# A change to a kernel

A Trainium2 kernel in raw Bass. Each change is traced through the code before it is run; then its result is given, and at the end why.

## The inputs

From the reference program:

~~~python
D_MODEL = 1024
BATCH = 1
SEQ = 256
DEPTH = 2
CHUNK = 64
Q_BLOCK = 128
PLE_DIM = 256
MLA_HEADS = 16
MLA_Q_LORA = D_MODEL // 2
MLA_KV_LORA = D_MODEL // 4
MLA_NOPE = 128
MLA_ROPE = 64
MLA_V = 128
ROPE_THETA = 10000.0
GLA_HEADS = 4
GLA_QK = D_MODEL // 2
GLA_VD = D_MODEL
GLA_DK = GLA_QK // GLA_HEADS
GLA_DV = GLA_VD // GLA_HEADS
GLA_GATE_RANK = 16
GLA_TAU = 16.0
D_FF = 2816
CONV_W = 3
N_MLA = (DEPTH + 1) // 2
N_GLA = DEPTH // 2
DN_ALPHA = (2 * DEPTH) ** 0.25
DN_BETA = (8 * DEPTH) ** -0.25
EPS = 1e-5
NEG_INF = -1e30
N_META = 16
N_A = DEPTH // 2
N_B = DEPTH - N_A
N_HEADS = 8
HEAD_DIM = D_MODEL // N_HEADS
CONV_WIDTH = 3
BLOCK = 128
PAD = (-N_META) % BLOCK
LN_EPS = 1e-5
DEEPNORM_ALPHA = (2 * DEPTH) ** 0.25
DEEPNORM_BETA = (8 * DEPTH) ** -0.25
NEG_INF_2 = -1e30
_drawn_inputs = setup_inputs
def setup_inputs(seed=0):
    out = dict(first_inputs(seed))
    for name, value in second_inputs(seed + 1).items():
        if name != "x":
            out[name + "_2"] = value
    return out
def setup_inputs(seed=0):
    import zlib
    import numpy as np
    out = dict(_drawn_inputs(seed))
    spreads = {}
    factors = {'mla_q_norm': 8.0,
     'mla_kv_norm': 8.0,
     'mla_w_uk': 2.784,
     'gla_b_a': 5.992,
     'gla_o_norm': 33.534,
     'ln1_g': 3.667,
     'ln1_b': 3.928,
     'ln2_g': 3.893,
     'ln2_b': 3.982,
     'ffn_conv_b': 8.0,
     'ple_b_gate': 54.844,
     'f_bias_2': 60.552}
    for name, (base, spread) in spreads.items():
        noise = np.random.default_rng([zlib.crc32(name.encode()), seed]).standard_normal(out[name].shape)
        drawn = base * np.exp(spread * noise) if base else spread * noise
        out[name] = __import__('jax').numpy.asarray(drawn.astype(out[name].dtype))
    for name, factor in factors.items():
        out[name] = (out[name] * factor).astype(out[name].dtype)
    return out
~~~

## The kernel

This version passes the check below. Parts that the changes do not touch are left out, as marked.

~~~python
from contextlib import ExitStack
import numpy as np
import concourse.bass as bass
from concourse import mybir
F32 = mybir.dt.float32
F32R = mybir.dt.float32r
I32 = mybir.dt.int32
ALU = mybir.AluOpType
ACT = mybir.ActivationFunctionType
AX_X = mybir.AxisListType.X
P = 128
D = 1024
KD = D // P
SEQ = 256
META = 16
T = META + SEQ
TOK = slice(META, T)
FF = 2816
NF = FF // P
UNIT = 8 * P
BANKS = 4
# ... lines 22 to 24 left out
ALPHA = 4 ** 0.25
EPS = 1e-5
NEG = -1e30
MLA_SCALE = 192 ** -0.5
ATT_SCALE = 128 ** -0.5
GLA_SCALE = 128 ** -0.5
GLA_TAU = 16.0
# ... lines 32 to 42 left out
BASE = {}
UNITS = 0
for _name, _n in PHASES:
    BASE[_name] = UNITS
    UNITS += _n
LN = {"mla": 0, "ffn0": 1, "gla": 2, "ffn1": 3, "ffn2": 4, "conv": 5, "ffn3": 6, "ffn4": 7, "att": 8, "ffn5": 9}
X_SPLIT = {}
for _i, _s in enumerate(["init", "ln0", "ln1", "ple0", "ln2", "ln3", "ple1", "ln4", "ln5", "ln6", "ln7", "ln8"]):
    X_SPLIT[_s] = 8 * _i
H_SPLIT = {}
_c = 0
for _s, _n in (("mla", 16), ("ffn0", NF), ("gla", 8), ("ffn1", NF), ("ffn2", NF), ("conv", 8),
               ("ffn3", NF), ("ffn4", NF), ("att", 8), ("ffn5", NF)):
# ... lines 56 to 61 stand in the diff
NPAR = 0
for _name, _n in VECS:
    COL[_name] = NPAR
    NPAR += _n
CONSTS = [("ident", P), ("suffix", P), ("swap", P), ("chunk_of", 2), ("inv_freq", 1), ("rope_sign", 1), ("one16", 1)]
CCOL = {}
# ... lines 68 to 72 left out
    return slice(0, T) if f in (2, 3) else TOK
def build(nc, stream, xT, metaT, pT, pos, params, consts, causal, wa2, out):
    ctx = ExitStack()
    with ctx:
        def sb(name, shape, dt=F32):
            return ctx.enter_context(nc.sbuf_tensor(name, shape, dt))
        def sem(name):
            return ctx.enter_context(nc.semaphore(name))
        raw_at = -(-nc.sbuf_base // 32) * 32
        raw = sb("raw", [P, SLOTS, UNIT])
        w_hi = sb("w_hi", [P, SLOTS, UNIT], F32R)
        w_lo = nc.alloc_sbuf_tensor_at("w_lo", [P, SLOTS, UNIT], F32R, offset=raw_at)
        x = sb("x", [P, KD, T])
# ... lines 86 to 93 stand in the diff
        tmp = sb("tmp", [P, 3072])
        mu = sb("mu", [P, T])
        var = sb("var", [P, T])
        acc1 = sb("acc1", [P, T])
# ... lines 98 to 101 left out
        cols = sb("cols", [P, 60])
# ... lines 103 to 105 left out
        ps = ctx.enter_context(nc.psum_tensor("ps", [P, 8, 512], F32))
# ... lines 107 to 113 left out
        ident = con[:, CCOL["ident"]:CCOL["ident"] + P]
# ... lines 115 to 124 left out
        vm = view(work, 4096, 2, 1024)
# ... lines 126 to 138 left out
        k_sh = view(work, 0, 8, T)
        v_sh = view(work, 2176, 3, 1024)
        neg_c = view(work, 5248, T)
        cum_c = view(work, 5520, T)
# ... lines 143 to 150 left out
        a_q = view(yf, 0, 8, SEQ)
# ... lines 152 to 163 left out
        sm_m = view(tmp, 1408, 2, 384)
        pt_m = view(tmp, 2176, 2, 384)
# ... lines 166 to 174 left out
        mask_a = view(tmp, 544, 416)
        sm_a = view(tmp, 960, 2, 416)
        pt_a = view(tmp, 1792, 2, 384)
        ptm_a = view(tmp, 2560, 2, SEQ)
        cq_col = view(cols, 44, 2, 8)
        w_landed = [sem(f"w_landed{i}") for i in range(SLOTS)]
        w_hi_ready = sem("w_hi_ready")
        w_lo_ready = sem("w_lo_ready")
        unit_done = sem("unit_done")
        in_x, in_meta, in_pos, in_par, in_con, in_p, in_causal, in_wa2, out_done = (
            sem(n) for n in ("in_x", "in_meta", "in_pos", "in_par", "in_con", "in_p", "in_causal", "in_wa2", "out_done"))
        zeroed = sem("zeroed")
        x_hi_ready = sem("x_hi_ready")
        x_split = sem("x_split")
        meta_split = sem("meta_split")
        h_hi_ready = sem("h_hi_ready")
        h_split = sem("h_split")
# ... lines 192 to 194 left out
        y_ready = sem("y_ready")
# ... lines 196 to 223 left out
        scores = sem("scores")
        maxed = sem("maxed")
        exped = sem("exped")
        probs = sem("probs")
        turned = sem("turned")
        turned_sb = sem("turned_sb")
        mixed = sem("mixed")
# ... lines 231 to 270 left out
        ks_copied = sem("ks_copied")
        vT_copied = sem("vT_copied")
        vt_turned = sem("vt_turned")
        vs_copied = sem("vs_copied")
# ... lines 275 to 280 stand in the diff
        cols_of = {name: slice(0, T) if name in ("ffn2", "conv", "ffn3") else TOK for name in LN}
        def each_unit(phase, body, n=None, first=0):
            n = n or dict(PHASES)[phase]
            base = BASE[phase] + first
            for i in range(n):
                body(base + i, (base + i) % BANKS, i, i // 2, i % BANKS)
# ... lines 287 to 303 left out
        def _(act):
# ... lines 305 to 308 left out
            def hi_next(u):
                hi(u + AHEAD)
            steps = [0]
            def link(ins):
                steps[0] += 1
                ins.then_inc(act_step, 1)
                act.wait_ge(act_step, steps[0])
            def squares(k, tiles, cols):
                for n in tiles:
                    act.wait_ge(y_ready, KD * k + n + 1)
                    nc.scalar.activation(sq[:, n, cols], y[:, n, cols], ACT.Square).then_inc(sq_ready, 1)
            cell = [0]
            def spare(func):
                at = cell[0]
# ... lines 323 to 341 left out
            def exponentials(a, w0, w1, sm):
                at = 4 * (a % 2)
                act.wait_ge(maxed, a + 1)
                for b, part in ((0, slice(0, w0)), (1, slice(w0, w0 + w1))):
# ... lines 346 to 352 stand in the diff
                    if 0 < t <= n_heads:
                        a = first + t - 1
                        act.wait_ge(turned, a + 1)
# ... lines 356 to 364 stand in the diff
                        nc.scalar.activation(h_hi[:, h_base + t - 2, TOK], ps[:, a % 2, 0:SEQ], ACT.Copy).then_inc(h_hi_ready, 1)
            def ffn(f):
                cw = ffn_cols(f)
                n_cols = cw.stop - cw.start
                conv = f in CONV_FFNS
                def up(u, slot, i, j, r):
                    jb = r // 2
                    if conv:
                        act.wait_ge(unit_done, u + 1)
                        tap, done = ((f_tg, gate_tap), (f_tu, up_tap))[r % 2]
                        nc.scalar.activation(tap[:, jb, 0:n_cols], ps[:, slot, 0:n_cols], ACT.Identity,
                                             scale=par[:, bass.ds(COL["conv_w"] + (3 * f + 2) * 2 * NF + i, 1)],
                                             bias=par[:, bass.ds(COL["conv_b"] + f * 2 * NF + i, 1)]).then_inc(done, 1)
                        hi_next(u)
                        if r % 2 == 0:
                            act.wait_ge(gate_conv, f * NF + j + 1)
                            nc.scalar.activation(f_act[:, jb, 0:n_cols], f_tg[:, jb, 0:n_cols],
                                                 ACT.Gelu_apprx_tanh).then_inc(gated, 1)
                    else:
                        hi_next(u)
                        if r % 2 == 0:
                            act.wait_ge(unit_done, u + 1)
                            nc.scalar.activation(f_act[:, jb, 0:n_cols], ps[:, slot, 0:n_cols], ACT.Silu).then_inc(gated, 1)
                    if r % 2 == 1:
                        act.wait_ge(h_ready, f * NF + j + 1)
                        nc.scalar.activation(h_hi[:, bass.ds(j, 1), cw], f_h[:, jb:jb + 1, 0:n_cols],
                                             ACT.Copy).then_inc(h_hi_ready, 1)
# ... lines 392 to 426 left out
            def plain(phase, k, cw, per=1):
                early = 3 if per == 1 else 0
                for i in range(early):
                    hi_next(BASE[phase] + i)
                for i in range(dict(PHASES)[phase]):
                    if i >= early:
                        hi_next(BASE[phase] + i)
                    if i % per == per - 1:
                        squares(k, [i // per], cw)
# ... lines 436 to 467 left out
            for half in range(2):
                warm(ACT.Exp)
                for phase, n, what in (("mla_qn", 4, "qn"), ("mla_qr", 2, "qr"), ("mla_kn", 2, "kn"), ("mla_v", 2, "v")):
# ... lines 471 to 473 left out
                    for i in range(n):
# ... lines 475 to 477 left out
                        if what == "qn":
                            nc.scalar.activation(qn[:, 2 * i:2 * i + 2, :].rearrange("p a b -> p (a b)"), ps[:, slot, :],
                                                 ACT.Copy).then_inc(q_copied, 1)
                        elif what == "qr":
                            nc.scalar.activation(qr_raw[:, 2 * i:2 * i + 2, :].rearrange("p a b -> p (a b)"),
                                                 ps[:, slot, :], ACT.Copy).then_inc(qr_copied, 1)
                        elif what == "kn":
                            for b, bank in enumerate((slot, 6 + i)):
                                nc.scalar.activation(
                                    kn[:, 4 * i + 2 * b:4 * i + 2 * b + 2, :].rearrange("p a b -> p (a b)"),
                                    ps[:, bank, :], ACT.Copy).then_inc(k_copied, 1)
                        else:
                            for m, bank in enumerate((slot, 6 + i)):
# ... lines 491 to 497 stand in the diff
            ffn(0)
            projected(0, 0)
            layer_norm(LN["ffn0"], TOK)
# ... lines 501 to 504 left out
            act.wait_ge(unit_done, u + 1)
# ... lines 506 to 530 left out
            nc.scalar.activation(g_dec.rearrange("p a b -> p (a b)"), ps[:, 4, 0:16], ACT.Exp,
                                 scale=1.0 / GLA_TAU).then_inc(dec_ready, 1)
# ... lines 533 to 599 left out
            for n in range(8):
                u = BASE["kv_v"] + n
                act.wait_ge(unit_done, u + 1)
                if n >= 2:
                    act.wait_ge(vt_turned, n - 1)
                nc.scalar.activation(vT[:, n % 2, :], ps[:, u % BANKS, 0:T], ACT.Copy).then_inc(vT_copied, 1)
                hi_next(u)
            u = BASE["kv_f"]
            act.wait_ge(unit_done, u + 1)
            nc.scalar.activation(f_z[0:8, :], ps[0:8, u % BANKS, 0:T], ACT.Identity, bias=pcol("f_bias")[0:8, :]).then_inc(f_logit, 1)
            link(nc.scalar.activation(f_t[0:8, :], ps[0:8, u % BANKS, 0:T], ACT.Abs, bias=pcol("f_bias")[0:8, :]))
# ... lines 611 to 629 stand in the diff
        @block.gpsimd
        def _(pool):
            steps = [0]
            def sums(k, tiles, cw):
                for n in range(1, tiles):
                    pool.wait_ge(y_ready, KD * k + n + 1)
                    pool.wait_ge(sq_ready, KD * k + n + 1)
                    last = n == tiles - 1
                    for acc, src in ((acc1, y), (acc2, sq)):
                        first = src[:, 0, cw] if n == 1 else acc[:, cw]
# ... lines 640 to 653 left out
        def _(dve):
# ... lines 655 to 659 left out
            def lo_next(u):
                lo(u + AHEAD)
            steps = [0]
            def link(*ins):
                steps[0] += 1
                ins[-1].then_inc(dve_step, 1)
                dve.wait_ge(dve_step, steps[0])
            def residual(k, n, bank, cw):
                nc.vector.scalar_tensor_tensor(y[:, n, cw], x[:, n, cw], ALPHA, ps[:, bank, 0:cw.stop - cw.start],
                                               ALU.mult, ALU.add).then_inc(y_ready, 1)
            def layer_norm(k, cw, split):
# ... lines 671 to 683 left out
                for n in range(KD + 1):
# ... lines 685 to 689 left out
                    if n >= 1 and k < 9:
                        m = n - 1
                        dve.wait_ge(x_hi_ready, X_SPLIT[split] + m + 1)
                        nc.vector.tensor_tensor(a_lo[:, m, cw], x[:, m, cw], a_hi[:, m, cw].bitcast(F32),
                                                ALU.subtract).then_inc(x_split, 1)
            def masked(t, first, w0, w1, sm, mask, mla):
                a = first + t
                at, bank = 4 * (a % 2), 4 + a % 2
                dve.wait_ge(scores, a + 1)
                if t >= 2:
                    dve.wait_ge(turned, a - 1)
                if mla:
                    link(nc.vector.scalar_tensor_tensor(sm[:, a % 2, :], ps[:, bank, 0:w0 + w1], MLA_SCALE, mask,
# ... lines 703 to 711 stand in the diff
                                        negate=True).then_inc(maxed, 1)
            def attention(first, n_heads, h_base, h_tile, w0, w1, sm, mask, mla):
                for t in range(1, n_heads + 3):
# ... lines 715 to 732 stand in the diff
                conv = f in CONV_FFNS
                base = H_SPLIT[f"ffn{f}"]
                def taps(t, jb, slot, i, dve_count):
                    w = COL["conv_w"] + 3 * f * 2 * NF
                    nc.vector.scalar_tensor_tensor(t[:, jb, 1:SEQ], ps[:, slot, 0:SEQ - 1],
                                                   par[:, bass.ds(w + 2 * NF + i, 1)], t[:, jb, 1:SEQ],
                                                   ALU.mult, ALU.add).then_inc(tapped, 1)
# ... lines 740 to 742 left out
                def up(u, slot, i, j, r):
# ... lines 744 to 752 left out
                    if conv:
# ... lines 754 to 756 left out
                        dve.wait_ge(up_conv, f * NF + j + 1)
                        nc.vector.tensor_tensor(f_h[:, jb, 0:n_cols], f_tu[:, jb, 0:n_cols], f_act[:, jb, 0:n_cols],
                                                ALU.mult).then_inc(h_ready, 1)
                    else:
                        dve.wait_ge(unit_done, u + 1)
                        nc.vector.scalar_tensor_tensor(f_h[:, jb, 0:n_cols], ps[:, slot, 0:n_cols], 0.5,
                                                       f_act[:, jb, 0:n_cols], ALU.mult, ALU.mult).then_inc(h_ready, 1)
                    lo_next(u)
                    dve.wait_ge(h_hi_ready, base + j + 1)
                    nc.vector.tensor_tensor(h_lo[:, bass.ds(j, 1), cw], f_h[:, jb:jb + 1, 0:n_cols],
# ... lines 767 to 773 stand in the diff
                    last = BASE[f"down{f}"] + 11 * half + 10
                    each_unit(f"down{f}", down, 10, 11 * half)
                    for n in range(4):
                        if n < 3:
                            dve.wait_ge(down_tile, 6 * f + 3 * half + n + 1)
                        else:
# ... lines 780 to 785 stand in the diff
                u = BASE[f"gate{l}"]
                for n in range(KD):
                    dve.wait_ge(sig_ready, KD * l + n + 1)
                    link(nc.vector.tensor_tensor(f_act[:, n % 2, 0:SEQ], f_act[:, n % 2, 0:SEQ], pp[:, n, :], ALU.mult))
                    nc.vector.tensor_tensor(x[:, n, TOK], x[:, n, TOK], f_act[:, n % 2, 0:SEQ], ALU.add).then_inc(px_ready, 1)
                    if n < KD - 1:
                        lo_next(u + n)
                    for m in ([n - 1] if 0 < n < KD - 1 else [n - 1, n] if n else []):
                        dve.wait_ge(x_hi_ready, X_SPLIT[f"ple{l}"] + m + 1)
                        nc.vector.tensor_tensor(b_lo[:, m, TOK], x[:, m, TOK], b_hi[:, m, TOK].bitcast(F32),
                                                ALU.subtract).then_inc(x_split, 1)
# ... lines 797 to 802 stand in the diff
            def split_p(l):
                for n in range(2):
                    dve.wait_ge(p_hi, 2 * l + n + 1)
                    nc.vector.tensor_tensor(b_lo[:, n, TOK], p_raw[:, n, :], b_hi[:, n, TOK].bitcast(F32),
                                            ALU.subtract).then_inc(p_split, 1)
            def plain(phase, k, cw, per=1):
                n_units = dict(PHASES)[phase]
                early = 3 if per == 1 else 0
                for i in range(early):
                    lo_next(BASE[phase] + i)
                for i in range(n_units):
                    u = BASE[phase] + i
                    if i % per == per - 1:
                        dve.wait_ge(unit_done, u + 1)
                        residual(k, i // per, (u - per + 1) % BANKS, cw)
                        for back in reversed(range(per)):
                            if i - back >= early:
                                lo_next(u - back)
# ... lines 821 to 974 left out
            for n in range(8):
# ... lines 976 to 987 left out
                dve.wait_ge(unit_done, u + 3)
                nc.vector.tensor_tensor(f_h[:, nb, :], ps[:, (u + 2) % BANKS, 0:T], f_tu[:, nb, :], ALU.mult).then_inc(hc_ready, 1)
                lo_next(u + 2)
                dve.wait_ge(h_hi_ready, H_SPLIT["conv"] + n + 1)
                nc.vector.tensor_tensor(h_lo[:, n, :], f_h[:, nb, :], h_hi[:, n, :].bitcast(F32),
                                        ALU.subtract).then_inc(h_split, 1)
            plain("conv_out", LN["conv"], slice(0, T))
# ... lines 995 to 1000 stand in the diff
                lo_next(BASE["kv_v"] + n)
                if n > 0:
                    values(n - 1)
            values(7)
            lo_next(BASE["kv_f"])
            dve.wait_ge(f_ln, 1)
            dve.wait_ge(f_logit, 1)
            nc.vector.memset(f_one[0:8, :], 1.0)
            link(nc.vector.scalar_tensor_tensor(f_z[0:8, :], f_z[0:8, :], 0.0, f_t[0:8, :], ALU.min, ALU.subtract))
            link(nc.vector.tensor_tensor_scan(cum_c[0:8, :], f_one[0:8, :], f_z[0:8, :], 0.0, ALU.mult, ALU.add))
# ... lines 1011 to 1026 stand in the diff
        @block.tensor
        def _(pe):
            def three(dst, wh, wl, xh, xl, first, last):
                nc.tensor.matmul(dst, wh, xh, start=first, stop=False, skip_group_check=True)
                nc.tensor.matmul(dst, wh, xl, start=False, stop=False, skip_group_check=True)
                return nc.tensor.matmul(dst, wl, xh, start=False, stop=last, skip_group_check=True)
            def tile(u, t):
                return w_hi[:, u % SLOTS, t * P:(t + 1) * P], w_lo[:, u % SLOTS, t * P:(t + 1) * P]
            def keep_busy(n, bank=5):
                for _ in range(n):
                    nc.tensor.matmul(ps[:, bank, 0:P], ones[:, :], ones[:, :], start=True, stop=True, skip_group_check=True)
            def whole(cw, src_hi, src_lo, shift=0):
                def body(u, slot, i, j, r):
                    pe.wait_ge(w_lo_ready, u + 1)
                    for k in range(KD):
                        ins = three(ps[:, (slot + shift) % BANKS, 0:cw.stop - cw.start], *tile(u, k), src_hi[:, k, cw], src_lo[:, k, cw],
                                    k == 0, k == KD - 1)
                    ins.then_inc(unit_done, 1)
                return body
            def opening(phase, cw, src_hi, src_lo, split, count, n_units):
                base = BASE[phase]
                pe.wait_ge(w_lo_ready, base + n_units)
                for k in range(KD):
                    pe.wait_ge(split, count + k + 1)
                    for u in range(base, base + n_units):
                        ins = three(ps[:, u % BANKS, 0:cw.stop - cw.start], *tile(u, k), src_hi[:, k, cw],
                                    src_lo[:, k, cw], k == 0, k == KD - 1)
                        if k == KD - 1:
                            ins.then_inc(unit_done, 1)
            def stream_product(phase, cw, src_hi, src_lo, x_stage, n_units=3):
                opening(phase, cw, src_hi, src_lo, x_split, X_SPLIT[x_stage], n_units)
                each_unit(phase, whole(cw, src_hi, src_lo), dict(PHASES)[phase] - n_units, n_units)
            def stats(k, cw, pooled, busy=24):
                n_cols = cw.stop - cw.start
                pe.wait_ge(sums_ready, 2 * k + 2)
                for bank, acc in ((6, acc1), (7, acc2)):
                    nc.tensor.matmul(ps[:, bank, 0:n_cols], ones[:, :], acc[:, cw], start=True, stop=False, skip_group_check=True)
                for n in range(pooled, KD):
                    for bank, src, ready in ((6, y, y_ready), (7, sq, sq_ready)):
                        pe.wait_ge(ready, KD * k + n + 1)
                        ins = nc.tensor.matmul(ps[:, bank, 0:n_cols], ones[:, :], src[:, n, cw], start=False,
# ... lines 1068 to 1078 stand in the diff
                        pe.wait_ge(w_lo_ready, u + 1)
                        if half == 0:
                            pe.wait_ge(h_split, base + 2 * i + 4)
                        for kk in range(2):
# ... lines 1083 to 1086 left out
                        ins.then_inc(unit_done, 1)
# ... lines 1088 to 1104 left out
            def project(l, i):
# ... lines 1106 to 1111 left out
                for q in range(4):
                    dst = ps[:, 4 + q // 2, (q % 2) * SEQ:(q % 2 + 1) * SEQ]
                    for k in range(2):
                        ins = three(dst, *tile(u, 2 * q + k), b_hi[:, k, TOK], b_lo[:, k, TOK], k == 0, k == 1)
                ins.then_inc(unit_done, 1)
            def wide(phase, cw, k, h_count):
                opening(phase, cw, h_hi, h_lo, h_split, h_count - KD, 4)
                for i in range(4, 8):
                    u = BASE[phase] + i
# ... lines 1121 to 1140 stand in the diff
                    if t + 2 < n_heads:
                        pe.wait_ge(maxed, a + 1)
# ... lines 1143 to 1162 stand in the diff
            stream_product("mla_in", TOK, a_hi, a_lo, "init", 1)
            for n in range(6):
                at = 0 if n < 4 else SEQ
                pe.wait_ge(c_copied, 2 * n + 2)
                ins = nc.tensor.matmul(ps[:, 6, at:at + SEQ], ones[:, :], c_sq[:, n, :], start=n in (0, 4), stop=n in (3, 5),
                                       skip_group_check=True)
# ... lines 1169 to 1173 left out
            for half in range(2):
# ... lines 1175 to 1200 left out
                for i in range(2):
                    u = BASE[f"mla_kn{half}"] + i
                    pe.wait_ge(w_lo_ready, u + 1)
                    for q in range(4):
                        bank = u % BANKS if q < 2 else 6 + i
# ... lines 1206 to 1209 left out
                def mla_scores(t, bank):
                    for b, at, width in ((0, 0, P), (1, P, SEQ)):
                        block_q = slice(b * P, (b + 1) * P)
                        dst = ps[:, bank, at:at + width]
                        nc.tensor.matmul(dst, qn[:, t, block_q], kn[:, t, 0:width], start=True, stop=False,
                                         skip_group_check=True)
                        ins = nc.tensor.matmul(dst, qr[:, t // 2, block_q], krm[:, t % 2, 0:width], start=False, stop=True,
                                               skip_group_check=True)
# ... lines 1218 to 1221 left out
                for t in range(2):
                    mla_scores(t, 4 + t).then_inc(scores, 1)
                for i in range(2):
                    u = BASE[f"mla_v{half}"] + i
                    pe.wait_ge(w_lo_ready, u + 1)
                    for m in range(2):
                        tokens = slice(META + m * P, META + (m + 1) * P)
                        for k in range(2):
                            w = slice(512 * k, 512 * k + 512)
                            ins = three(ps[:, u % BANKS if m == 0 else 6 + i, :], b_hi[:, 4 + k, tokens], b_lo[:, 4 + k, tokens],
# ... lines 1232 to 1241 stand in the diff
                pe.wait_ge(w_lo_ready, u + 1)
                for k in range(8):
                    ins = three(ps[:, (slot - second) % BANKS, 0:SEQ], *tile(u, k), h_hi[:, 8 * second + k, TOK],
                                h_lo[:, 8 * second + k, TOK], second == 0 and k == 0, second == 1 and k == 7)
                ins.then_inc(unit_done, 1)
# ... lines 1247 to 1364 left out
                    turn_values(n - 1)
            u = BASE["kv_f"]
            whole(slice(0, T), a_hi, a_lo)(u, u % BANKS, 0, 0, 0)
            turn_values(7)
# ... lines 1369 to 1401 stand in the diff
    k, n = w.shape
    return w.reshape(k // P, P, n // P, P).transpose(2, 0, 1, 3)
def _units(tiles):
# ... lines 1405 to 1410 left out
def _mla_units(i):
# ... lines 1412 to 1416 left out
    for half in (slice(0, 8), slice(8, 16)):
        wide = slice(half.start * P, half.stop * P)
# ... lines 1419 to 1428 left out
def _stream(i):
    yield from _mla_units(i)
    for l in range(2):
        up = i["ffn_w_up"][l]
# ... lines 1433 to 1489 left out
    first = np.where(np.arange(META + P)[None, :] <= META + q, 0.0, NEG)
# ... lines 1491 to 1496 left out
    consts, causal = _constants()
# ... lines 1498 to 1518 left out
~~~

## The check

Each version is built for the chip and then run in the instruction-level simulator with its race detector on. The run must end, and the outputs must be finite and agree with the reference within bounds. A version can fail by a data race, a semaphore race, a deadlock, NaN or inf, wrong values, a read of memory that it has not written, or a refusal by the build. The simulator fills memory that was never written with NaN and refuses most reads of bytes that still belong to an earlier tile.

## Change 1, to the kernel above

~~~diff
--- before.py
+++ after.py
@@ -56,6 +56,8 @@
     H_SPLIT[_s] = _c
     _c += _n
 CONV_FFNS = (0, 1)
+ATT_Q_BANK = (0, 1, 2, 0, 1, 0, 1, 0)
+ATT_O_BANK = {4: 4, 5: 5, 6: 2, 7: 3}
 VECS = [("q_norm", 4), ("kv_norm", 2), ("o_norm", 8), ("ln_g", 10 * 8), ("ln_b", 10 * 8),
         ("conv_w", 2 * 3 * 2 * NF), ("conv_b", 2 * 2 * NF), ("ple_b", 2 * 8), ("sconv_w", 3 * 8), ("f_bias", 1)]
 COL = {}
@@ -86,8 +88,10 @@
         y = sb("y", [P, KD, T])
         a_hi = sb("a_hi", [P, KD, T], F32R)
         a_lo = sb("a_lo", [P, KD, T], F32R)
+        b_at = -(-nc.sbuf_base // 32) * 32
         b_hi = sb("b_hi", [P, KD, T], F32R)
         b_lo = sb("b_lo", [P, KD, T], F32R)
+        mask_c = nc.alloc_sbuf_tensor_at("mask_c", [P, 8, 416], F32, offset=b_at)
         h_hi = sb("h_hi", [P, NF, T], F32R)
         h_lo = sb("h_lo", [P, NF, T], F32R)
         work = sb("work", [P, 8192])
@@ -275,6 +279,9 @@
         f_logit = sem("f_logit")
         f_ln = sem("f_ln")
         c_ready = sem("c_ready")
+        v_zeroed = sem("v_zeroed")
+        c_spread = sem("c_spread")
+        mask_ready = sem("mask_ready")
         cq_ready = sem("cq_ready")
         cq_copied = sem("cq_copied")
         aq_copied = sem("aq_copied")
@@ -346,7 +353,7 @@
                     nc.scalar.activation(sm[:, a % 2, part], sm[:, a % 2, part], ACT.Exp,
                                          bias=cols[:, at + b:at + b + 1],
                                          accum_out=cols[:, at + 2 + b:at + 3 + b]).then_inc(exped, 1)
-            def attention(first, n_heads, h_base, w0, w1, sm, pt, ptm):
+            def attention(first, n_heads, h_base, w0, w1, sm, pt):
                 for t in range(n_heads + 2):
                     if 2 <= t < n_heads:
                         exponentials(first + t, w0, w1, sm)
@@ -356,9 +363,6 @@
                         if a - first >= 2:
                             act.wait_ge(mixed, a - 1)
                         nc.scalar.activation(pt[:, a % 2, :], ps[:, 6 + a % 2, 0:384], ACT.Copy).then_inc(turned_sb, 1)
-                        if ptm is not None:
-                            nc.scalar.activation(ptm[0:META, a % 2, :], ps[0:META, 2 + a % 2, 0:SEQ],
-                                                 ACT.Copy).then_inc(turned_sb, 1)
                     if t >= 2:
                         a = first + t - 2
                         act.wait_ge(mixed, a + 1)
@@ -491,7 +495,7 @@
                                 nc.scalar.activation(vm[:, m, 512 * i:512 * i + 512], ps[:, bank, :],
                                                      ACT.Copy).then_inc(v_copied, 1)
                         hi_next(u)
-                attention(8 * half, 8, 8 * half, 128, 256, sm_m, pt_m, None)
+                attention(8 * half, 8, 8 * half, 128, 256, sm_m, pt_m)
             plain("mla_o", LN["mla"], TOK, 2)
             layer_norm(LN["mla"], TOK)
             load_p(0)
@@ -611,19 +615,39 @@
             hi_next(u)
             link(nc.scalar.activation(f_t[0:8, :], f_t[0:8, :], ACT.Exp, scale=-1.0))
             nc.scalar.activation(f_t[0:8, :], f_t[0:8, :], ACT.Ln, bias=1.0).then_inc(f_ln, 1)
+            act.dma_start(mask_a, causal).then_inc(in_causal, 16)
             ffn(4)
             layer_norm(LN["ffn4"], TOK)
             warm(ACT.Exp)
-            act.dma_start(mask_a, causal).then_inc(in_causal, 16)
-            for n in range(8):
+            def query(n):
                 u = BASE["att_q"] + n
                 act.wait_ge(unit_done, u + 1)
-                nc.scalar.activation(a_q[:, n, :], ps[:, u % BANKS, 0:SEQ], ACT.Copy, scale=ATT_SCALE).then_inc(aq_copied, 1)
+                nc.scalar.activation(a_q[:, n, :], ps[:, ATT_Q_BANK[n], 0:SEQ], ACT.Copy, scale=ATT_SCALE).then_inc(aq_copied, 1)
                 hi_next(u)
-            for t in range(2):
-                exponentials(16 + t, 144, 272, sm_a)
-            attention(16, 8, 0, 144, 272, sm_a, pt_a, ptm_a)
-            plain("att_o", LN["att"], TOK)
+            for n in range(3):
+                query(n)
+            for i in range(-2, 9):
+                a = 16 + i
+                if 0 <= i < 8:
+                    act.wait_ge(turned, a + 1)
+                    if i >= 2:
+                        act.wait_ge(mixed, a - 1)
+                    nc.scalar.activation(pt_a[:, a % 2, :], ps[:, 6 + a % 2, 0:384], ACT.Copy).then_inc(turned_sb, 1)
+                    nc.scalar.activation(ptm_a[:, a % 2, :], ps[:, 2 + a % 2, SEQ:512], ACT.Copy).then_inc(turned_sb, 1)
+                if 1 <= i:
+                    act.wait_ge(mixed, a)
+                    nc.scalar.activation(h_hi[:, i - 1, TOK], ps[:, 2 + (a - 1) % 2, 0:SEQ], ACT.Copy).then_inc(h_hi_ready, 1)
+                if i + 2 < 8:
+                    exponentials(a + 2, 144, 272, sm_a)
+                if i + 5 < 8:
+                    query(i + 5)
+                if 3 <= i < 6:
+                    hi_next(BASE["att_o"] + i - 3)
+            squares(LN["att"], range(4), TOK)
+            for i in range(3, 8):
+                hi_next(BASE["att_o"] + i)
+                if i >= 4:
+                    squares(LN["att"], [i], TOK)
             layer_norm(LN["att"], TOK)
             ffn(5)
             layer_norm(LN["ffn5"], TOK)
@@ -703,9 +727,9 @@
                                                         ALU.mult, ALU.add))
                 else:
                     nc.vector.scalar_tensor_tensor(sm[:, a % 2, 0:w0], ps[:, bank, 0:w0],
-                                                   cq_col[:, 0, t:t + 1], mask[:, 0:w0], ALU.add, ALU.add)
+                                                   cq_col[:, 0, t:t + 1], mask[:, t, 0:w0], ALU.add, ALU.add)
                     link(nc.vector.scalar_tensor_tensor(sm[:, a % 2, w0:w0 + w1], ps[:, bank, w0:w0 + w1],
-                                                        cq_col[:, 1, t:t + 1], mask[:, w0:w0 + w1],
+                                                        cq_col[:, 1, t:t + 1], mask[:, t, w0:w0 + w1],
                                                         ALU.add, ALU.add))
                 nc.vector.tensor_reduce(cols[:, at:at + 1], sm[:, a % 2, 0:w0], AX_X, ALU.max, negate=True)
                 nc.vector.tensor_reduce(cols[:, at + 1:at + 2], sm[:, a % 2, w0:w0 + w1], AX_X, ALU.max,
@@ -715,18 +739,20 @@
                     if 2 <= t < n_heads:
                         masked(t, first, w0, w1, sm, mask, mla)
                     if 0 < t <= n_heads:
-                        a = first + t - 1
-                        at = 4 * (a % 2)
-                        dve.wait_ge(exped, 2 * a + 2)
-                        link(nc.vector.reciprocal(cols[:, 8 + at:10 + at], cols[:, at + 2:at + 4]))
-                        nc.vector.tensor_scalar(sm[:, a % 2, 0:w0], sm[:, a % 2, 0:w0], cols[:, 8 + at:9 + at], None, ALU.mult)
-                        nc.vector.tensor_scalar(sm[:, a % 2, w0:w0 + w1], sm[:, a % 2, w0:w0 + w1],
-                                                cols[:, 9 + at:10 + at], None, ALU.mult).then_inc(probs, 1)
+                        normalized(first + t - 1, w0, w1, sm)
                     if t >= 3:
-                        n = h_tile + t - 3
-                        dve.wait_ge(h_hi_ready, h_base + t - 2)
-                        nc.vector.tensor_tensor(h_lo[:, n, TOK], ps[:, (first + t - 3) % 2, 0:SEQ], h_hi[:, n, TOK].bitcast(F32),
-                                                ALU.subtract).then_inc(h_split, 1)
+                        mixed_low(first + t - 3, h_base + t - 2, h_tile + t - 3, (first + t - 3) % 2)
+            def normalized(a, w0, w1, sm):
+                at = 4 * (a % 2)
+                dve.wait_ge(exped, 2 * a + 2)
+                link(nc.vector.reciprocal(cols[:, 8 + at:10 + at], cols[:, at + 2:at + 4]))
+                nc.vector.tensor_scalar(sm[:, a % 2, 0:w0], sm[:, a % 2, 0:w0], cols[:, 8 + at:9 + at], None, ALU.mult)
+                nc.vector.tensor_scalar(sm[:, a % 2, w0:w0 + w1], sm[:, a % 2, w0:w0 + w1],
+                                        cols[:, 9 + at:10 + at], None, ALU.mult).then_inc(probs, 1)
+            def mixed_low(a, h_count, n, bank):
+                dve.wait_ge(h_hi_ready, h_count)
+                nc.vector.tensor_tensor(h_lo[:, n, TOK], ps[:, bank, 0:SEQ], h_hi[:, n, TOK].bitcast(F32),
+                                        ALU.subtract).then_inc(h_split, 1)
             def ffn(f):
                 cw = ffn_cols(f)
                 n_cols = cw.stop - cw.start
@@ -767,7 +793,16 @@
                                             h_hi[:, bass.ds(j, 1), cw].bitcast(F32), ALU.subtract).then_inc(h_split, 1)
                 def down(u, slot, i, j, r):
                     lo_next(u)
-                each_unit(f"up{f}", up)
+                if f == 4:
+                    dve.wait_ge(in_causal, 16)
+                for i in range(2 * NF):
+                    u = BASE[f"up{f}"] + i
+                    up(u, u % BANKS, i, i // 2, u % BANKS)
+                    if f == 4 and 8 <= i < 16:
+                        head_mask(i - 8)
+                    if f == 4 and i == 16:
+                        dve.wait_ge(cq_ready, 1)
+                        nc.vector.tensor_copy(cq_col.rearrange("p a b -> p (a b)"), ps[:, 4, 0:16]).then_inc(cq_copied, 1)
                 if conv:
                     split_p(f)
                 for half in range(2):
@@ -780,6 +815,10 @@
                             dve.wait_ge(unit_done, last + 1)
                         residual(LN[f"ffn{f}"], 4 * half + n, 4 * (1 - half) + n, cw)
                     lo_next(last)
+            def head_mask(t):
+                dve.wait_ge(c_spread, t + 1)
+                nc.vector.tensor_tensor(mask_c[:, t, 0:144], ps[:, 4 + t % 4, 0:144], mask_a[:, 0:144], ALU.add)
+                nc.vector.tensor_tensor(mask_c[:, t, 144:416], ps[:, 4 + t % 4, 0:T], mask_a[:, 144:416], ALU.add).then_inc(mask_ready, 1)
             def embedding(l):
                 lo_next(BASE[f"proj{l}"] + 1)
                 dve.wait_ge(pp_copied, 4 * (l + 1))
@@ -797,6 +836,7 @@
                 lo_next(u + KD - 1)
             def values(n):
                 dve.wait_ge(vt_turned, n + 1)
+                dve.wait_ge(v_zeroed, 1)
                 nc.vector.tensor_copy(v_sh[0:META, 0, n * P:(n + 1) * P], ps[0:META, 4 + n % 2, 0:P]).then_inc(vs_copied, 1)
                 nc.vector.tensor_copy(v_sh[:, 1:3, n * P:(n + 1) * P],
                                       ps[:, 4 + n % 2, P:3 * P].rearrange("p (a b) -> p a b", a=2)).then_inc(vs_copied, 1)
@@ -995,6 +1035,7 @@
             layer_norm(LN["conv"], slice(0, T), "ln5")
             ffn(3)
             layer_norm(LN["ffn3"], slice(0, T), "ln6")
+            nc.vector.memset(v_sh[:, 0, :], 0.0).then_inc(v_zeroed, 1)
             for n in range(8):
                 lo_next(BASE["kv_k"] + n)
             for n in range(8):
@@ -1011,16 +1052,30 @@
             nc.vector.tensor_scalar(neg_c[0:8, :], cum_c[0:8, :], -1.0, None, ALU.mult).then_inc(c_ready, 1)
             ffn(4)
             layer_norm(LN["ffn4"], TOK, "ln7")
-            for n in range(8):
+            for n in range(3):
                 lo_next(BASE["att_q"] + n)
-            dve.wait_ge(cq_ready, 1)
-            nc.vector.tensor_copy(cq_col.rearrange("p a b -> p (a b)"), ps[:, 4, 0:16]).then_inc(cq_copied, 1)
             dve.wait_ge(cq_copied, 1)
-            dve.wait_ge(in_causal, 16)
-            for t in range(2):
-                masked(t, 16, 144, 272, sm_a, mask_a, False)
-            attention(16, 8, H_SPLIT["att"], 0, 144, 272, sm_a, mask_a, False)
-            plain("att_o", LN["att"], TOK)
+            for i in range(-2, 9):
+                if i + 2 < 8:
+                    masked(i + 2, 16, 144, 272, sm_a, mask_c, False)
+                if 0 <= i + 1 < 8:
+                    normalized(16 + i + 1, 144, 272, sm_a)
+                if 1 <= i:
+                    mixed_low(16 + i - 1, H_SPLIT["att"] + i, i - 1, 2 + (16 + i - 1) % 2)
+                if i + 5 < 8:
+                    lo_next(BASE["att_q"] + i + 5)
+                if 3 <= i < 6:
+                    lo_next(BASE["att_o"] + i - 3)
+            u = BASE["att_o"]
+            for i in range(4):
+                dve.wait_ge(unit_done, u + 2 * (i // 2) + 2)
+                nc.vector.scalar_tensor_tensor(y[:, i, TOK], x[:, i, TOK], ALPHA, ps[:, i // 2, (i % 2) * SEQ:(i % 2 + 1) * SEQ],
+                                               ALU.mult, ALU.add).then_inc(y_ready, 1)
+            lo_next(u + 3)
+            for i in range(4, 8):
+                dve.wait_ge(unit_done, u + i + 1)
+                residual(LN["att"], i, ATT_O_BANK[i], TOK)
+                lo_next(u + i)
             layer_norm(LN["att"], TOK, "ln8")
             ffn(5)
             layer_norm(LN["ffn5"], TOK, None)
@@ -1068,11 +1123,32 @@
                                                stop=n == KD - 1, skip_group_check=True)
                 ins.then_inc(stats_ready, 1)
                 keep_busy(busy)
+            def spread_c(t):
+                pe.wait_ge(c_ready, 1)
+                if t >= 4:
+                    pe.wait_ge(mask_ready, t - 3)
+                nc.tensor.matmul(ps[:, 4 + t % 4, 0:T], ident[0:8, t:t + 1].to_broadcast([8, P]), neg_c[0:8, :],
+                                 start=True, stop=True, skip_group_check=True).then_inc(c_spread, 1)
+            def turn_c():
+                pe.wait_ge(mask_ready, 8)
+                for b in range(2):
+                    ins = nc.tensor.matmul(ps[:, 4, 8 * b:8 * b + 8], cum_c[0:8, META + b * P:META + (b + 1) * P], ident[0:8, 0:8],
+                                           start=True, stop=True, skip_group_check=True)
+                ins.then_inc(cq_ready, 1)
             def ffn(f, src_hi, src_lo, x_stage):
                 cw = ffn_cols(f)
                 n_cols = cw.stop - cw.start
                 base = H_SPLIT[f"ffn{f}"]
-                stream_product(f"up{f}", cw, src_hi, src_lo, x_stage)
+                opening(f"up{f}", cw, src_hi, src_lo, x_split, X_SPLIT[x_stage], 3)
+                for i in range(3, 2 * NF):
+                    u = BASE[f"up{f}"] + i
+                    whole(cw, src_hi, src_lo)(u, u % BANKS, i, i // 2, i % BANKS)
+                    if f == 4 and 8 <= i < 16:
+                        spread_c(i - 8)
+                    if f == 4 and i == 16:
+                        turn_c()
+                if f == 4:
+                    pe.wait_ge(cq_copied, 1)
                 for half in range(2):
                     bank = 4 * (1 - half)
                     def down(u, slot, i, j, r):
@@ -1121,20 +1197,17 @@
                     pe.wait_ge(y_ready, KD * k + i - 3)
                     whole(cw, h_hi, h_lo)(u, u % BANKS, i, i // 2, i % BANKS)
                 stats(k, cw, 6)
-            def attention(first, n_heads, h_base, scores_of, pt, ptm, p_of, value, per, meanwhile=None):
+            def attention(first, n_heads, h_base, scores_of, pt, p_of, value):
                 def mix(t):
                     a = first + t
-                    pe.wait_ge(turned_sb, per(t))
+                    pe.wait_ge(turned_sb, a + 1)
                     if t >= 2:
                         pe.wait_ge(h_split, h_base + t - 1)
-                    v0, v1, v_meta = value(t)
+                    v0, v1 = value(t)
                     nc.tensor.matmul(ps[:, a % 2, 0:SEQ], v0, pt[:, a % 2, 0:SEQ], start=True, stop=False,
                                      skip_group_check=True)
-                    ins = nc.tensor.matmul(ps[:, a % 2, P:SEQ], v1, pt[:, a % 2, SEQ:384], start=False, stop=ptm is None,
+                    ins = nc.tensor.matmul(ps[:, a % 2, P:SEQ], v1, pt[:, a % 2, SEQ:384], start=False, stop=True,
                                            skip_group_check=True)
-                    if ptm is not None:
-                        ins = nc.tensor.matmul(ps[:, a % 2, 0:SEQ], v_meta, ptm[0:META, a % 2, :], start=False, stop=True,
-                                               skip_group_check=True)
                     ins.then_inc(mixed, 1)
                 for t in range(n_heads):
                     a = first + t
@@ -1143,20 +1216,13 @@
                         scores_of(t + 2, 4 + a % 2).then_inc(scores, 1)
                     pe.wait_ge(probs, a + 1)
                     if t >= 2:
-                        pe.wait_ge(turned_sb, per(t - 2))
+                        pe.wait_ge(turned_sb, a - 1)
                     p0, p1 = p_of(a)
-                    k0 = META if ptm is not None else 0
-                    for s, src in enumerate((p0[:, k0:k0 + P], p1[:, k0:k0 + P], p1[:, k0 + P:k0 + 2 * P])):
+                    for s, src in enumerate((p0[:, 0:P], p1[:, 0:P], p1[:, P:2 * P])):
                         ins = nc.tensor.transpose(ps[:, 6 + a % 2, s * P:(s + 1) * P], src, ident)
-                    if ptm is not None:
-                        for b, p in enumerate((p0, p1)):
-                            ins = nc.tensor.matmul(ps[0:META, 2 + a % 2, b * P:(b + 1) * P], p[:, 0:META], ident,
-                                                   start=True, stop=True, skip_group_check=True)
                     ins.then_inc(turned, 1)
                     if t > 0:
                         mix(t - 1)
-                if meanwhile:
-                    meanwhile()
                 mix(n_heads - 1)
             pe.wait_ge(zeroed, 1)
             keep_busy(20)
@@ -1232,10 +1298,9 @@
                                         w_hi[:, u % SLOTS, w], w_lo[:, u % SLOTS, w], k == 0, k == 1)
                     ins.then_inc(unit_done, 1)
                 pe.wait_ge(v_copied, 4 * half + 4)
-                attention(8 * half, 8, H_SPLIT["mla"] + 8 * half, mla_scores, pt_m, None,
+                attention(8 * half, 8, H_SPLIT["mla"] + 8 * half, mla_scores, pt_m,
                           lambda a: (sm_m[:, a % 2, 0:P], sm_m[:, a % 2, P:384]),
-                          lambda t: (vm[:, 0, t * P:(t + 1) * P], vm[:, 1, t * P:(t + 1) * P], None),
-                          lambda t, half=half: 8 * half + t + 1)
+                          lambda t: (vm[:, 0, t * P:(t + 1) * P], vm[:, 1, t * P:(t + 1) * P]))
             pe.wait_ge(h_split, H_SPLIT["ffn0"])
             def mla_o(u, slot, i, j, r):
                 second = r % 2
@@ -1369,33 +1434,84 @@
             pe.wait_ge(vs_copied, 16)
             ffn(4, a_hi, a_lo, "ln6")
             stats(LN["ffn4"], TOK, 4)
-            stream_product("att_q", TOK, a_hi, a_lo, "ln7")
-            pe.wait_ge(c_ready, 1)
-            for b in range(2):
-                ins = nc.tensor.matmul(ps[:, 4, 8 * b:8 * b + 8], cum_c[0:8, META + b * P:META + (b + 1) * P], ident[0:8, 0:8],
-                                       start=True, stop=True, skip_group_check=True)
-            ins.then_inc(cq_ready, 1)
-            pe.wait_ge(cq_copied, 1)
-            keep_busy(9)
-            pe.wait_ge(aq_copied, 8)
-            pe.wait_ge(cq_copied, 1)
-            def att_scores(t, bank):
+            u_q, u_o = BASE["att_q"], BASE["att_o"]
+            pe.wait_ge(w_lo_ready, u_q + 3)
+            for k in range(KD):
+                pe.wait_ge(x_split, X_SPLIT["ln7"] + k + 1)
+                for n in range(3):
+                    ins = three(ps[:, ATT_Q_BANK[n], 0:SEQ], *tile(u_q + n, k), a_hi[:, k, TOK], a_lo[:, k, TOK], k == 0, k == KD - 1)
+                    if k == KD - 1:
+                        ins.then_inc(unit_done, 1)
+            def att_query(n):
+                pe.wait_ge(w_lo_ready, u_q + n + 1)
+                pe.wait_ge(aq_copied, {3: 1, 4: 2, 5: 4, 6: 5, 7: 6}[n])
+                for k in range(KD):
+                    ins = three(ps[:, ATT_Q_BANK[n], 0:SEQ], *tile(u_q + n, k), a_hi[:, k, TOK], a_lo[:, k, TOK], k == 0, k == KD - 1)
+                ins.then_inc(unit_done, 1)
+            def att_scores(t):
+                a = 16 + t
+                pe.wait_ge(aq_copied, t + 1)
+                if t >= 2:
+                    pe.wait_ge(maxed, a - 1)
                 for b, at, width in ((0, 0, META + P), (1, META + P, T)):
-                    dst = ps[:, bank, at:at + width]
-                    nc.tensor.matmul(dst, a_q[:, t, b * P:(b + 1) * P], k_sh[:, t, 0:width], start=True, stop=False,
-                                     skip_group_check=True)
-                    ins = nc.tensor.matmul(dst, ident[0:8, t:t + 1].to_broadcast([8, P]), neg_c[0:8, 0:width],
-                                           start=False, stop=True, skip_group_check=True)
-                return ins
-            for t in range(2):
-                att_scores(t, 4 + t).then_inc(scores, 1)
-            attention(16, 8, H_SPLIT["att"], att_scores, pt_a, ptm_a,
-                      lambda a: (sm_a[:, a % 2, 0:144], sm_a[:, a % 2, 144:416]),
-                      lambda t: (v_sh[:, 1, t * P:(t + 1) * P], v_sh[:, 2, t * P:(t + 1) * P],
-                                 v_sh[0:META, 0, t * P:(t + 1) * P]),
-                      lambda t: 16 + 2 * (t + 1))
+                    ins = nc.tensor.matmul(ps[:, 4 + a % 2, at:at + width], a_q[:, t, b * P:(b + 1) * P], k_sh[:, t, 0:width],
+                                           start=True, stop=True, skip_group_check=True)
+                ins.then_inc(scores, 1)
+            def att_turn(t):
+                a = 16 + t
+                pe.wait_ge(probs, a + 1)
+                if t >= 2:
+                    pe.wait_ge(turned_sb, 16 + 2 * (t - 1))
+                    pe.wait_ge(h_split, H_SPLIT["att"] + t - 1)
+                else:
+                    pe.wait_ge(aq_copied, 3)
+                p0, p1 = sm_a[:, a % 2, 0:144], sm_a[:, a % 2, 144:416]
+                for at, src in ((0, p0[:, META:META + P]), (P, p1[:, META:META + P]), (2 * P, p1[:, META + P:T])):
+                    nc.tensor.transpose(ps[:, 6 + a % 2, at:at + P], src, ident)
+                for at, src in ((SEQ, p0[:, 0:P]), (SEQ + P, p1[:, 0:P])):
+                    ins = nc.tensor.transpose(ps[:, 2 + a % 2, at:at + P], src, ident)
+                ins.then_inc(turned, 1)
+            def att_mix(t):
+                a = 16 + t
+                v = slice(t * P, (t + 1) * P)
+                pe.wait_ge(turned_sb, 16 + 2 * (t + 1))
+                nc.tensor.matmul(ps[:, 2 + a % 2, 0:SEQ], v_sh[:, 1, v], pt_a[:, a % 2, 0:SEQ], start=True, stop=False,
+                                 skip_group_check=True)
+                nc.tensor.matmul(ps[:, 2 + a % 2, P:SEQ], v_sh[:, 2, v], pt_a[:, a % 2, SEQ:384], start=False, stop=False,
+                                 skip_group_check=True)
+                nc.tensor.matmul(ps[:, 2 + a % 2, 0:SEQ], v_sh[:, 0, v], ptm_a[:, a % 2, :], start=False, stop=True,
+                                 skip_group_check=True).then_inc(mixed, 1)
+            def att_out(t):
+                if t == 0:
+                    pe.wait_ge(w_lo_ready, u_o + 4)
+                    pe.wait_ge(aq_copied, 8)
+                pe.wait_ge(h_split, H_SPLIT["att"] + t + 1)
+                for n in range(4):
+                    at = (n % 2) * SEQ
+                    ins = three(ps[:, n // 2, at:at + SEQ], *tile(u_o + n, t), h_hi[:, t, TOK], h_lo[:, t, TOK],
+                                t == 0 and n % 2 == 0, t == 7)
+                    if t == 7:
+                        ins.then_inc(unit_done, 1)
+            for i in range(-2, 9):
+                if 0 <= i < 8:
+                    att_turn(i)
+                if i + 2 < 8:
+                    att_scores(i + 2)
+                if 1 <= i:
+                    att_mix(i - 1)
+                if i + 5 < 8:
+                    att_query(i + 5)
+                elif i >= 3:
+                    att_out(i - 3)
+            att_out(6)
+            att_out(7)
             pe.wait_ge(h_split, H_SPLIT["ffn5"])
-            wide("att_o", TOK, LN["att"], H_SPLIT["ffn5"])
+            for n in range(4, 8):
+                pe.wait_ge(w_lo_ready, u_o + n + 1)
+                for k in range(KD):
+                    ins = three(ps[:, ATT_O_BANK[n], 0:SEQ], *tile(u_o + n, k), h_hi[:, k, TOK], h_lo[:, k, TOK], k == 0, k == KD - 1)
+                ins.then_inc(unit_done, 1)
+            stats(LN["att"], TOK, 6)
             ffn(5, a_hi, a_lo, "ln8")
             stats(LN["ffn5"], TOK, 4, 0)
 def _tiles(w):
~~~

### Trace

1. The diff in order.
- Tables: `ATT_Q_BANK`, `ATT_O_BANK`.
- `mask_c` [P,8,416] is placed at `b_at`, over `b_hi`/`b_lo`.
- New semaphores: `v_zeroed`, `c_spread`, `mask_ready`.
- ACT: `attention` loses `ptm`; the causal DMA into `mask_a` moves before `ffn(4)`; the final attention is a new loop, i from -2 to 8.
- DVE: `masked` takes a per-head mask; `normalized` and `mixed_low` are factored out; `ffn` replaces `each_unit(f"up{f}", up)` by its own loop with `head_mask` and the `cq_col` copy; `values` waits `v_zeroed`; `v_sh[:, 0, :]` is zeroed; new attention and output loops.
- PE: `spread_c` and `turn_c` (banks 4 to 7); `ffn` opens and loops by itself; MLA attention loses `ptm`; the final attention is rewritten on banks 0 to 7.

2. `mask_c` placement. `b_hi` and `b_lo` hold 2176 floats each, 4352 in a row; `mask_c` needs 8*416 = 3328. It fits and adds no space. Could a `b_hi` reader still be live? The printed uses of b are the MLA operands, `split_p` and the `ple` splits, all before ffn4; ffn4 and ffn5 read `a_hi`. `head_mask` runs only inside ffn4, behind `opening`'s waits. Closed on the printed lines.

3. `spread_c` and `head_mask`. At PE i = 8..11, t = 0..3 go to banks 4..7; at i = 12, t = 4 waits `mask_ready` 1. `head_mask(0)` follows DVE unit 8 and waits `c_spread` 1, which PE posts after unit 8. The last, t = 7, waits `mask_ready` 4. `turn_c` waits 8, after `head_mask(7)` at i = 15, and DVE takes `cq_ready` after i = 16. Up units use banks 0..3, so the banks are disjoint. The lhsT is [8,128] broadcast from `ident`, the rhs `neg_c` [8,272]: legal shapes, as the former score product had. In itself the order has no cycle.

4. `mask_a` early load. Could f_h or f_act sit there? Their views are among the left-out lines, so this cannot be settled. DVE does wait `in_causal` 16 before reading.

5. Meta part. `v_sh[:, 0, :]` is zeroed, then `values` writes rows 0..15 after `v_zeroed` 1. The new transposes of `p0[:, 0:P]` and `p1[:, 0:P]` give 128 key rows; rows 16..127 meet zero rows of v. Numerically the meta part is unchanged. PSUM: the transposes fill columns 256..511 of bank 2 + a%2, and mix writes columns 0..255 with start=True. The Trainium skill's PSUM page says that flag clears bits over the bank but not data, so the transposed half survives; ACT has copied it anyway, by `turned_sb` 16+2(t+1). Closed.

6. Final attention by hand. Query 3 on bank 0 waits `aq_copied` 1 (query 0 copied); query 4 on bank 1 waits 2; query 5 on bank 0 waits 4; query 6 on bank 1 waits 5; query 7 on bank 0 waits 6. Each names the last reader of its bank. Turn 0 writes bank 2's upper half and waits `aq_copied` 3. Turn 2 waits `turned_sb` 18 and `h_split` base+1, which is `mixed_low` of head 0. For `att_out`, t = 0 waits `aq_copied` 8 before banks 0 and 1; n = 0 and n = 2 carry start, n = 1 and n = 3 find clear bits and overwrite. Output banks 4, 5, 2, 3 come after `h_split` for all eight heads. No cycle appears.

7. The DVE `ffn` loop. The removed call was `each_unit(f"up{f}", up)`, which calls `body(base + i, (base + i) % BANKS, i, i // 2, i % BANKS)`. The replacement is `up(u, u % BANKS, i, i // 2, u % BANKS)`. The last argument, r, was i % 4 and is now u % 4. Is that the same number? Only if `BASE["up{f}"]` is a multiple of 4. PE's new loop kept `i % BANKS`, though `whole` ignores it. ACT's printed `up` still uses r with `jb = r // 2` and gate/up parity `r % 2`; whether ACT's call still goes through `each_unit` is left out, but the diff does not touch it.

8. The base of up0. `PHASES` is left out, so it is formed from printed lines. Each half of MLA has qn 4, qr 2, kn 2, v 2 = 10 units; two halves give 20. `mla_o` runs per = 2 over 8 tiles: 16 units. `mla_in` gives six normalised tiles (4 for q, 2 for kv; the loop `for n in range(6)`), and the shared 64-wide rope key, used as `krm[:, t % 2, ...]` against paired-head `qr`, takes one more tile: 7 units of eight 128x128 tiles. If nothing else precedes it, up0 starts at 7 + 20 + 16 = 43, and 43 % 4 = 3. The seven is inferred, not printed.

9. First trips of ffn 0 with base 43. It is a conv FFN (`CONV_FFNS = (0, 1)`).
- ACT, i = 0, r = 0: writes `f_tg[:, 0]`, posts `gate_tap`, then waits `gate_conv` 1 before the Gelu.
- DVE, i = 0, r = 43 % 4 = 3: parity odd, jb = 1. It takes the up-projection role for j = 0, where the printed tail waits `up_conv` 1, multiplies `f_tu[:, 1]` by `f_act[:, 1]`, and waits `h_hi_ready`.
- The up tap for j = 0 is posted by ACT only at i = 1, r = 1, after its wait on `gate_conv` 1.
The gate's convolution needs DVE's taps on `f_tg`, which DVE would reach only at i = 1 (r = 0). So ACT waits for the gate taps, and DVE waits for an up tap that ACT issues later. The exact waits in `up` and at the end of `taps` are left out, but either form needs the gate handled first.

10. Could another base rescue it? A base of 1 or 3 mod 4 swaps gate and up and closes the same cycle. A base of 2 keeps parity but swaps jb: DVE would use pair 1 of `f_tg`, `f_tu` and `f_act` while ACT filled pair 0. Only base 0 mod 4 for all six up phases is harmless. That `each_unit` hands over slot and r as two different values suggests that the bases are not aligned. Downstream, the loop serves every f, so ffn0 is reached long before the new attention.

11. Forecast. The bank rotation, mask buffer and new semaphores close on the printed lines; the `mask_a` overlap stays open. The deciding change is r = `u % BANKS` on DVE against `i % BANKS` on ACT. With up0 at unit 43, ACT and DVE should wait on each other in the first pair of ffn0, on every schedule, so a deadlock is expected first. The remaining doubt is the unprinted `PHASES` table.

Verdict before the run: it deadlocks (chance of passing: 13 in 100).

### Result

The version deadlocked.

~~~text
DeadlockException: Deadlock detected!
simulate(): machine quiescent with 54 timeline(s) still parked — deadlock:
  core 0 I-1557: parked on SemWait { wait: SyncWait { sync_type: semaphore, id: 165, ant_name: Some("gate_conv"), wait_mode: sem_ge_imm, wait_value: Some(1), wait_reg: None }, receive_overhead_ns: 8 }
  core 0 I-157: parked on SemWait { wait: SyncWait { sync_type: semaphore, id: 109, ant_name: Some("unit_done"), wait_mode: sem_ge_imm, wait_value: Some(48), wait_reg: None }, receive_overhead_ns: 0 }
  core 0 I-4066: parked on SemWait { wait: SyncWait { sync_type: semaphore, id: 128, ant_name: Some("y_ready"), wait_mode: sem_ge_imm, wait_value: Some(10), wait_reg: None }, receive_overhead_ns: 8 }
[cut]
~~~

## Trying a fix

Step 9 found this. `gate_conv` 1 is ACT's wait at f = 0, j = 0; `y_ready` 10 fits Pool's k = 1, n = 1, downstream. The owner of `unit_done` 48 is not named, and the list is cut. DVE's `r` needs `i % BANKS`; PE's new loop already passes it.

~~~diff
--- before.py
+++ after.py
@@ -798,5 +798,5 @@
                 for i in range(2 * NF):
                     u = BASE[f"up{f}"] + i
-                    up(u, u % BANKS, i, i // 2, u % BANKS)
+                    up(u, u % BANKS, i, i // 2, i % BANKS)
                     if f == 4 and 8 <= i < 16:
                         head_mask(i - 8)
~~~

DVE gets the five arguments that `each_unit` passed, so gate and up parity and the pair index match ACT again in every FFN, whatever the phase base. No count or space total changes. What the deadlock may have hidden is everything after ffn0: the early load of `mask_a` into `tmp` 544..960 beside unprinted FFN views, the zeroed `v_sh` rows and the new attention loop. Its counts close by hand, so a pass is likely. Chance of passing: 79 in 100.

The patched version passed the check.

The pass confirms that DVE's role index was the fault, and the code behind it passes too. Restoring `i % BANKS` cures that order and gives up no part of the change; the check asks for no other mending. The base 43 is not confirmed, and the patched version was not run on a chip. That the indices match ACT's "in every FFN" rests partly on ACT's left-out call.

## Why change 1 failed

Two engines that share a pair of units must come to the same gate or up role and the same pair index for each unit; ACT's printed `up` takes both from r. Before the change `each_unit` protected this: it passed the slot from `base + i` and r from `i` alone, so an unaligned phase base moved only the bank. By the code's own waits a chip would hang as well (not run).

The trace in hindsight. Step 7 decided it, with steps 8 and 9 giving the base and the cycle. The run supports an odd base; 43 itself stays inferred, as step 8 admits, and step 9 rests on left-out waits in `up`.

Step 10, "closes the same cycle", is false for four of the six up phases: `CONV_FFNS = (0, 1)`, and ACT waits `gate_conv` only under `conv`. Its base-2 outcome was not run and rests partly on left-out lines of `up` and `taps`.

Step 2, "The printed uses of b are", omits `project`, which reads `b_hi` and `b_lo`.

The pass settles, for the simulator, the `mask_a` overlap left open in step 4 and the closings of steps 2, 3, 5 and 6; the patched version keeps all that code.

To carry over. When a helper that drives a loop is replaced by an inline loop on one engine, compare each argument's formula with the helper's: a bank index counted from the global unit and a role index counted from the phase start agree only if the phase base is a multiple of the modulus.
